# A change to a kernel

A Trainium2 kernel in Tile for eight cores. Each change is traced through the code before it is run; then its result is given, and at the end why.

## The inputs

From the reference program:

~~~python
D_MODEL = 2048
BATCH = 1
SEQ = 256
DEPTH = 1
HEAD_DIM = 128
N_HEADS_A = D_MODEL // (2 * HEAD_DIM)
N_KV_A = 2
N_HEADS_B = D_MODEL // (2 * HEAD_DIM)
N_KV_B = 2
N_HEADS = N_HEADS_A + N_HEADS_B
MIX_WIDTH = N_HEADS * HEAD_DIM
IDX_HEADS = 16
IDX_DIM = 64
TOPK_MAX = 256
WINDOW = 128
Q_BLOCK = 128
D_FF = 11 * D_MODEL // 4
CONV_WIDTH = 3
N_MOD = 6
EPS = 1e-6
NEG = -1e30
IN_WIDTH = (N_HEADS_A * HEAD_DIM + 2 * N_KV_A * HEAD_DIM + IDX_HEADS * IDX_DIM + IDX_DIM + IDX_HEADS
            + N_HEADS_B * HEAD_DIM + 2 * N_KV_B * HEAD_DIM)
kernel_name = "hymba_dsa_swa_sink_alibi_convffn_adaln"
_drawn_inputs = setup_float32
def setup_float32(seed: int = 0) -> dict:
    key = jax.random.key(0)
    ks = jax.random.split(key, 16)
    f32 = jnp.float32
    D = D_MODEL
    nrm = lambda k, shape, s: jax.random.normal(k, shape, f32) * s
    return {
        "x": nrm(ks[0], (BATCH, SEQ, D), 1.0),
        "c": nrm(ks[1], (BATCH, D), 1.0),
        "w_ada": nrm(ks[2], (DEPTH, D, N_MOD * D), 0.5 * D ** -0.5),
        "b_ada": nrm(ks[3], (DEPTH, N_MOD * D), 0.02),
        "g_mix": 1.0 + nrm(ks[4], (DEPTH, D), 0.02),
        "w_in": nrm(ks[5], (DEPTH, D, IN_WIDTH), D ** -0.5),
        "sinks": nrm(ks[6], (DEPTH, N_HEADS_B), 1.0),
        "w_o": nrm(ks[7], (DEPTH, MIX_WIDTH, D), MIX_WIDTH ** -0.5),
        "g_ffn": 1.0 + nrm(ks[8], (DEPTH, D), 0.02),
        "w_gate": nrm(ks[9], (DEPTH, D, D_FF), D ** -0.5),
        "w_up": nrm(ks[10], (DEPTH, D, D_FF), D ** -0.5),
        "conv_w": nrm(ks[11], (DEPTH, CONV_WIDTH, D_FF), CONV_WIDTH ** -0.5),
        "conv_b": nrm(ks[12], (DEPTH, D_FF), 0.02),
        "w_down": nrm(ks[13], (DEPTH, D_FF, D), D_FF ** -0.5),
        "g_final": 1.0 + nrm(ks[14], (D,), 0.02),
    }
def setup_float32(seed=0):
    import zlib
    import numpy as np
    out = dict(_drawn_inputs(seed))
    spreads = {}
    factors = {'g_mix': 3.582, 'sinks': 8.372, 'g_ffn': 8.0, 'conv_b': 23.875, 'g_final': 7.625}
    for name, (base, spread) in spreads.items():
        noise = np.random.default_rng([zlib.crc32(name.encode()), seed]).standard_normal(out[name].shape)
        drawn = base * np.exp(spread * noise) if base else spread * noise
        out[name] = __import__('jax').numpy.asarray(drawn.astype(out[name].dtype))
    for name, factor in factors.items():
        out[name] = (out[name] * factor).astype(out[name].dtype)
    return out
def setup_inputs():
    return {k: jnp.asarray(v).astype(jnp.bfloat16) for k, v in setup_float32(0).items()}
~~~

## The kernel

This version passes the check below.

~~~python
import ml_dtypes
import numpy as np
from concourse import mybir
import concourse.bass as bass
BF = mybir.dt.bfloat16
F32 = mybir.dt.float32
ALU = mybir.AluOpType
ACT = mybir.ActivationFunctionType
AX = mybir.AxisListType
ET = mybir.EngineType
CO = ("core_a", "core_b", "hbm")
GROUPS = [list(range(8))]
D = 2048
NEG = -1e30
EPS = 1e-6
PICKED = -3e38
QS = 128.0 ** -0.5
def input_shard_spec():
    return {
        "w_gate": (None, None, CO),
        "w_up": (None, None, CO),
        "w_down": (None, None, CO),
        "w_o": (None, None, CO),
    }
def _tables():
    bf = ml_dtypes.bfloat16
    slopes = (2.0 ** (-8.0 * np.arange(1, 17, dtype=np.float32) / 16)).astype(np.float32)
    sl = [slopes[0::2], slopes[1::2]]
    p = np.arange(128)
    ca = np.zeros((128, 160), np.float32)
    ca[:, :128] = np.eye(128)
    ca[p, 128 + p % 32] = 1.0
    cb = np.zeros((128, 768), np.float32)
    for br in range(2):
        for g in range(2):
            o = (br * 2 + g) * 128
            cb[p % 32, o + p] = 1.0
            s = sl[br][g * 4 + p // 32]
            for row in range(3):
                part = s.astype(bf).astype(np.float32)
                cb[32 + row, o + p] = part
                s = s - part
    for g in range(2):
        cb[g * 4 + p // 32, 512 + g * 128 + p] = 1.0
    per = np.zeros((8, 35, 2, 256), np.float32)
    st = np.zeros((8, 128, 2), np.float32)
    j = np.arange(256)
    for r in range(8):
        t = 32 * r + np.arange(32)
        dist = t[:, None] - j[None, :]
        per[r, :32, 0] = np.where(dist >= 0, 0.0, NEG)
        per[r, :32, 1] = np.where((dist >= 0) & (dist < 128), 0.0, NEG)
        per[r, 32:35] = j
        for g in range(2):
            st[r, :, g] = sl[1][g * 4 + p // 32] * t[p % 32]
    return ca.astype(bf), cb.astype(bf), per.reshape(8, 35, 512).astype(bf), st
def kernel(tc, ins, outs):
    with tc.manual_schedule(engines={ET.PE, ET.Activation, ET.DVE, ET.SP}):
        _body(tc, ins, outs)
def _body(tc, ins, outs):
    nc = tc.nc
    out = outs[0][0]
    ca_np, cb_np, per_np, st_np = _tables()
    ca_d = nc.inline_tensor(ca_np, name="tabca")
    cb_d = nc.inline_tensor(cb_np, name="tabcb")
    per_d = nc.inline_tensor(per_np, name="tabcore")
    st_d = nc.inline_tensor(st_np, name="tabslope")
    apid = nc.scalar.partition_id()
    vpid = nc.vector.partition_id()
    gpid = nc.gpsimd.partition_id()
    AG = ("repeat", "R p f -> S p R f")
    A2A = ("rearrange", "R p S f -> S p R f")
    def opened(n, shared):
        return tc.collective(replica_groups=GROUPS, shared_outs=shared, sems=n)
    def send(cc, sem, o, i, kind):
        inc = cc.remote_dma_broadcast_einops(o, i, remote_sem=sem, **{kind[0]: kind[1]})
        return inc, cc.last_trigger
    def after(inst, deps):
        for d in deps:
            tc.add_manual_dep(inst.ins, d.ins.name, mybir.DependencyInfo(mybir.DependencyClass.Sync, mybir.DependencyReason.DATA), reason="load order")
    def ld(o, i, deps=()):
        inst = nc.sync.dma_start(out=o, in_=i)
        after(inst, deps)
        return inst
    with (
        tc.sbuf_pool(name="w", bufs=1) as wp,
        tc.sbuf_pool(name="sb", bufs=1) as sb,
        tc.psum_pool(name="ps", bufs=8) as pp,
    ):
        def ps(dt=F32):
            n = 512 if dt == F32 else 1024
            return pp.tile([128, n], dt, name="ps", tag="ps")
        def pre_table(func):
            nc.scalar.activation(out=junk[:], in_=one[:], func=func)
        def warm(n, src=None):
            p = ps()
            for _ in range(n):
                nc.tensor.matmul(p[:, 0:512], lhsT=ca[:, 0:128], rhs=cb[:, 0:512] if src is None else src, start=True, stop=True)
        one = sb.tile([128, 1], F32, name="one")
        nc.vector.memset(one[:], 1.0)
        epst = sb.tile([128, 1], F32, name="epst")
        nc.vector.memset(epst[:], EPS)
        junk = sb.tile([128, 1], F32, name="junk")
        moda = sb.tile([128, 8, 3], F32, name="moda")
        shia = sb.tile([128, 8, 2], F32, name="shia")
        xTt = sb.tile([128, 16, 292], BF, name="xTt", tag="h", bufs=3)
        xTa = xTt[:].rearrange("p k c -> p (k c)")[:, 0:4096].rearrange("p (r k t) -> p r k t", r=8, k=16)
        xTav = xTa.rearrange("p r k t -> p r (k t)")
        qia = sb.tile([128, 8, 2, 32], BF, name="qia")
        qiav = qia[:].rearrange("p s h t -> p s (h t)")
        kxa = sb.tile([128, 8, 2, 32], BF, name="kxa")
        kxav = kxa[:].rearrange("p r e t -> p r (e t)")
        kva = sb.tile([128, 8, 256], BF, name="kva")
        qa = sb.tile([128, 8, 2, 32], BF, name="qa")
        qav = qa[:].rearrange("p s h t -> p s (h t)")
        oall = [sb.tile([128, 8, 256], BF, name=f"oa{br}") for br in range(2)]
        ya = [sb.tile([128, 8, 258], BF, name=f"ya{j}", tag="y4", bufs=2) for j in range(2)]
        sa = sb.tile([128, 8, 2], F32, name="sa")
        col1 = opened(12, [moda[:], shia[:], xTav, qiav, kxav, kva[:], qav, oall[0][:], oall[1][:], ya[0][:], ya[1][:], sa[:]])
        cc1 = col1.__enter__()
        free = list(cc1.sems)
        def post(o, i, kind):
            sem = free.pop(0)
            inc, trig = send(cc1, sem, o, i, kind)
            return sem, inc, o
        def arrive(*posts):
            for sem, inc, o in posts:
                cc1.wait_inc(sem, inc, acquire=[o])
        ca = sb.tile([128, 160], BF, name="ca")
        ld(ca[:], ca_d[:, :])
        cin = sb.tile([128, 16], BF, name="cin")
        ld(cin[:], ins["c"][0].rearrange("(p k) -> p k", k=16))
        pid = nc.sync.partition_id()
        pre_table(ACT.Exp)
        rows = sb.tile([14, 128], BF, name="rows")
        nc.scalar.dma_start(
            out=rows[0:12, :],
            in_=ins["b_ada"][0].rearrange("(m r j p) -> m r j p", m=6, r=8, j=2)[:, bass.ds(apid, 1), :, :],
        )
        nc.scalar.dma_start(out=rows[12:14, :], in_=ins["g_mix"][0][bass.ds(apid * 256, 256)].rearrange("(j p) -> j p", j=2))
        x32t = wp.tile([128, 16, 256], BF, name="x32", tag="wa", bufs=4)
        x32 = x32t[0:32].rearrange("p k c -> p (k c)")[:, 0:2048]
        ld(x32, ins["x"][0][bass.ds(pid * 32, 32), :])
        wada = ins["w_ada"][0].rearrange("(p k) (m n) -> p k m n", k=16, m=6)
        wa = {}
        def load_ada(m, deps=(), hs=(0, 1)):
            if 0 in hs:
                wa[m] = wp.tile([128, 16, 256], BF, name=f"wa{m}", tag="wa", bufs=4)
            for h in hs:
                ld(wa[m][:, h * 8:h * 8 + 8, :], wada[:, h * 8:h * 8 + 8, m, bass.ds(pid * 256, 256)], deps if h == hs[0] else ())
        load_ada(1)
        win = ins["w_in"][0].rearrange("(k p) n -> p k n", p=128)
        wqi = wp.tile([128, 16, 128], BF, name="wqi", tag="wqi")
        def load_qi(h, deps=()):
            ld(wqi[:, h * 8:h * 8 + 8, :], win[:, h * 8:h * 8 + 8, bass.ds(pid * 128 + 1536, 128)], deps)
        load_qi(0)
        load_qi(1)
        onesf = sb.tile([128, 128], F32, name="onesf")
        nc.vector.memset(onesf[:], 1.0)
        ones = sb.tile([128, 1], BF, name="ones")
        nc.vector.memset(ones[:], 1.0)
        ident = ca[:, 0:128]
        px0 = ps(BF)
        for k in range(16):
            nc.tensor.transpose(px0[:, k * 32:k * 32 + 32], x32[:, k * 128:k * 128 + 128], ident[0:32, 0:32])
        xs = sb.tile([128, 16, 32], BF, name="xs")
        nc.vector.tensor_copy(xs[:].rearrange("p k t -> p (k t)"), px0[:, 0:512])
        ce = sb.tile([128, 16], F32, name="ce")
        nc.scalar.activation(out=ce[:], in_=cin[:], func=ACT.Exp, scale=-1.0)
        nc.vector.tensor_scalar(out=ce[:], in0=ce[:], scalar1=1.0, scalar2=None, op0=ALU.add)
        nc.vector.reciprocal(out=ce[:], in_=ce[:])
        nc.vector.tensor_tensor(out=ce[:], in0=cin[:], in1=ce[:], op=ALU.mult)
        sc = sb.tile([128, 16, 2], BF, name="sc")
        nc.vector.tensor_copy(sc[:, :, 0], ce[:])
        nc.vector.tensor_tensor(out=sc[:, :, 1], in0=ce[:], in1=sc[:, :, 0], op=ALU.subtract)
        pre_table(ACT.Sqrt)
        vec = sb.tile([128, 18], F32, name="vec")
        identf = sb.tile([128, 128], F32, name="identf")
        self32 = sb.tile([128, 32], F32, name="self32")
        def ada_mm(m, hs=(0, 1), p=None):
            p = ps() if p is None else p
            for h in hs:
                for j in range(2):
                    for k in range(h * 8, h * 8 + 8):
                        nc.tensor.matmul(p[:, 2 * j:2 * j + 2], lhsT=wa[m][:, k, j * 128:j * 128 + 128], rhs=sc[:, k, :],
                                         start=(h + j + k == 0), stop=(k == 15), skip_group_check=True)
            return p
        def ada_out(p, m, dst, gain=None):
            q = sb.tile([128, 2, 2], F32, name="adq", bufs=2)
            nc.vector.tensor_copy(q[:].rearrange("p j c -> p (j c)"), p[:, 0:4])
            nc.vector.tensor_tensor(out=q[:, :, 0], in0=q[:, :, 0], in1=q[:, :, 1], op=ALU.add)
            last = nc.vector.tensor_tensor(out=(dst if gain is None else q[:, :, 1]), in0=q[:, :, 0], in1=vec[:, 2 * m:2 * m + 2], op=ALU.add)
            if gain is not None:
                last = nc.vector.scalar_tensor_tensor(out=dst, in0=q[:, :, 1], scalar=1.0, in1=vec[:, gain:gain + 2], op0=ALU.add, op1=ALU.mult)
            return last
        def ada(m, dst, gain=None):
            return ada_out(ada_mm(m), m, dst, gain)
        mod2 = sb.tile([128, 2], F32, name="mod2")
        WW = sb.tile([128, 16, 292], BF, name="WW", tag="h", bufs=3)
        mod = sb.tile([128, 3], F32, name="mod")
        nc.vector.memset(mod[:, 2:3], 0.0)
        nc.scalar.activation(out=WW[0:32].rearrange("p k c -> p (k c)")[:, 0:2048], in_=x32, func=ACT.Square, accum_out=mod[0:32, 2:3])
        p1 = ada_mm(1)
        pv = ps(BF)
        nc.tensor.transpose(pv[:, 0:14], rows[:], ident[0:14, 0:14])
        nc.vector.tensor_copy(vec[:, 0:14], pv[:, 0:14])
        lastm = ada_out(p1, 1, mod[:, 0:2], gain=12)
        pmod = post(moda[:], mod[:], AG)
        px = post(xTav, xs[:].rearrange("p k t -> p (k t)"), AG)
        nc.vector.tensor_copy(identf[:], ident)
        nc.vector.tensor_copy(self32[:], ca[:, 128:160])
        load_ada(0, [lastm])
        wki = wp.tile([128, 16, 80], BF, name="wki")
        ld(wki[:], win[:, :, 2560:2640])
        wkv = wp.tile([128, 16, 128], BF, name="wkv")
        def load_kv(h, deps=()):
            ld(wkv[:, h * 8:h * 8 + 8, :], win[:, h * 8:h * 8 + 8, bass.ds(pid * 128 + (pid // 4) * 2128 + 1024, 128)], deps)
        load_kv(0)
        warm(12, wa[1][:, 0:2, :])
        arrive(pmod)
        acol = moda[:, :, 0:2]
        def asc(k):
            return moda[:, k // 2, k % 2:k % 2 + 1]
        Wh, Wl = WW[:, :, 0:128], WW[:, :, 128:256]
        def whi(k):
            nc.scalar.activation(out=Wh[:, k, :], in_=wqi[:, k, :], func=ACT.Copy, scale=asc(k))
        def wlo(k):
            nc.vector.scalar_tensor_tensor(out=Wl[:, k, :], in0=wqi[:, k, :], scalar=asc(k), in1=Wh[:, k, :], op0=ALU.mult, op1=ALU.subtract)
        hT = sb.tile([128, 16, 292], BF, name="hT", tag="h", bufs=3)
        ALL = slice(0, 257)
        def hk(k):
            o = hT[:, k, 0:256].rearrange("p (r t) -> p r t", r=8)
            if k % 2 == 0:
                nc.scalar.activation(out=o, in_=xTa[:, :, k, :], func=ACT.Copy, scale=asc(k))
            else:
                nc.vector.tensor_scalar(out=o, in0=xTa[:, :, k, :], scalar1=asc(k), scalar2=None, op0=ALU.mult)
        pqi = ps()
        def mqi(k):
            for e, part in enumerate((Wh, Wl)):
                nc.tensor.matmul(pqi[:, 0:256], lhsT=part[:, k, :], rhs=xTa[:, :, k, :], start=(k == 0 and e == 0), stop=(k == 15 and e == 1))
        ho = sb.tile([128, 2, 16, 32], BF, name="ho")
        hof = sb.tile([128, 16, 32], F32, name="hof", tag="sq")
        rs8 = sb.tile([32, 8], F32, name="rs8")
        nc.scalar.activation(out=rs8[:], in_=moda[0:32, :, 2:3].rearrange("p r o -> p (r o)"), func=ACT.Sqrt, scale=1.0 / D, bias=epst[0:32, :])
        arrive(px)
        pss = ps()
        p0 = ps()
        rstd_b = sb.tile([128, 256], F32, name="rstd_b")
        for k in range(16):
            whi(k)
            wlo(k)
            mqi(k)
            if k == 7:
                nc.vector.reciprocal(out=rs8[:], in_=rs8[:])
                dss = sb.tile([32, 8, 32], F32, name="dss", tag="dss")
                nc.vector.tensor_tensor(out=dss[:], in0=self32[0:32].unsqueeze(1).broadcast_to([32, 8, 32]), in1=rs8[:].unsqueeze(2).broadcast_to([32, 8, 32]), op=ALU.mult)
                nc.vector.tensor_tensor(out=hof[:].rearrange("p (r j) t -> p r j t", j=2), in0=xs[:].rearrange("p (r j) t -> p r j t", j=2), in1=acol.unsqueeze(3).broadcast_to([128, 8, 2, 32]), op=ALU.mult)
            if k == 9:
                nc.tensor.matmul(pss[:, 0:256], lhsT=onesf[0:32, :], rhs=dss[:].rearrange("p r t -> p (r t)"), start=True, stop=True)
            if k == 10:
                ada_mm(0, (0,), p0)
            if k == 13:
                ada_mm(0, (1,), p0)
        nc.scalar.copy(out=ho[:, 0], in_=hof[:])
        nc.scalar.copy(out=rstd_b[:], in_=pss[:, 0:256])
        nc.vector.tensor_tensor(out=ho[:, 1], in0=hof[:], in1=ho[:, 0], op=ALU.subtract)
        lastm0 = ada_out(p0, 0, mod2[:])
        psh = post(shia[:], mod2[:], AG)
        qi = sb.tile([128, 256], F32, name="prj", bufs=3)
        nc.vector.tensor_tensor(out=qi[:], in0=pqi[:, 0:256], in1=rstd_b[:], op=ALU.mult)
        for k in range(8):
            hk(k)
        load_kv(1, [lastm0])
        wq = wp.tile([128, 16, 256], BF, name="wq", tag="wq")
        for h in range(2):
            ld(wq[:, h * 8:h * 8 + 8, :], win[:, h * 8:h * 8 + 8, bass.ds(pid * 256 + (pid // 4) * 1616, 256)])
        warm(3, wa[1][:, 0:2, :])
        pki = ps()
        for k in range(16):
            for e in range(2):
                nc.tensor.matmul(pki[0:80, 0:32], lhsT=wki[:, k, :], rhs=ho[:, e, k, :], start=(k == 0 and e == 0), stop=(k == 15 and e == 1))
        arrive(psh)
        shc = sb.tile([128, 16, 2], BF, name="shc")
        shf = shia[:].rearrange("p r j -> p (r j)")
        nc.vector.tensor_copy(shc[:, :, 0], shf)
        nc.vector.tensor_tensor(out=shc[:, :, 1], in0=shf, in1=shc[:, :, 0], op=ALU.subtract)
        pb = ps()
        for k in range(16):
            nc.tensor.matmul(pb[:, 0:2], lhsT=wqi[:, k, :], rhs=shc[:, k, :], start=(k == 0), stop=(k == 15))
        for k in range(16):
            nc.tensor.matmul(pki[0:80, 64:66], lhsT=wki[:, k, :], rhs=shc[:, k, :], start=(k == 0), stop=(k == 15), skip_group_check=True)
        for k in range(8, 16):
            hk(k)
        nc.vector.tensor_copy(hT[:, :, 256], shf)
        warm(2, wa[1][:, 0:2, :])
        def fin(p, n, scale=1.0, eng=nc.vector):
            c = sb.tile([128, 1], F32, name="bw", bufs=4)
            eng.tensor_scalar(out=c[0:n, :], in0=p[0:n, 256:257], scalar1=scale, scalar2=None, op0=ALU.mult)
            r = sb.tile([128, 256], F32, name="prj", bufs=3)
            eng.scalar_tensor_tensor(out=r[0:n, :], in0=p[0:n, 0:256], scalar=scale, in1=rstd_b[0:n, :], op0=ALU.mult, op1=ALU.mult)
            return c, r
        c = sb.tile([128, 1], F32, name="bw", bufs=4)
        nc.vector.tensor_reduce(out=c[:], in_=pb[:, 0:2], axis=AX.X, op=ALU.add)
        qis = sb.tile([128, 8, 2, 32], BF, name="qis")
        q3 = qi[:].rearrange("p (s t) -> p s t", s=8)
        half = [slice(0, 64), slice(64, 128)]
        kc = sb.tile([80, 33], F32, name="kc")
        kx = sb.tile([128, 2, 32], BF, name="kx")
        for h in range(2):
            hp = half[h]
            nc.scalar.activation(out=qis[hp, :, h, :], in_=q3[hp], func=ACT.Identity, bias=c[hp, :])
        nc.vector.tensor_reduce(out=kc[:, 0:1], in_=pki[0:80, 64:66], axis=AX.X, op=ALU.add)
        nc.vector.tensor_tensor(out=kc[:, 1:33], in0=pki[0:80, 0:32], in1=rstd_b[0:80, bass.ds(vpid * 32, 32)], op=ALU.mult)
        for h in range(2):
            nc.scalar.activation(out=kx[half[h], 0, :], in_=kc[0:64, 1:33], func=ACT.Identity, bias=kc[0:64, 0:1])
        for h in range(2):
            hp, lp = half[h], half[1 - h]
            nc.vector.scalar_tensor_tensor(out=qis[lp, :, h, :], in0=q3[hp], scalar=c[hp, :], in1=qis[hp, :, h, :], op0=ALU.add, op1=ALU.subtract)
        for h in range(2):
            lastq = nc.vector.scalar_tensor_tensor(out=kx[half[h], 1, :], in0=kc[0:64, 1:33], scalar=kc[0:64, 0:1], in1=kx[half[h], 0, :], op0=ALU.add, op1=ALU.subtract)
        pre_table(ACT.Exp)
        pqia = post(qiav, qis[:].rearrange("p s h t -> p s (h t)"), A2A)
        arrive(pqia, post(kxav, kx[:].rearrange("p e t -> p (e t)"), AG))
        wgu = wp.tile([128, 16, 1408], BF, name="wgu")
        wgv = ins["w_gate"][0].rearrange("(k p) n -> p k n", p=128)
        wuv = ins["w_up"][0].rearrange("(k p) n -> p k n", p=128)
        def load_gu(lo, hi, src, slo, deps=(), hs=(0, 1), n=8):
            for h in hs:
                ld(wgu[:, h * n:h * n + n, lo:hi], src[:, h * n:h * n + n, slo:slo + hi - lo], deps if h == hs[0] else ())
        per = sb.tile([35, 2, 256], BF, name="per")
        after(ld(per[:], per_d[:, :, :].rearrange("r p (b j) -> r p b j", b=2)[bass.ds(pid, 1)].rearrange("r p b j -> (r p) b j")), [lastq])
        rowsb = sb.tile([4, 128], BF, name="rowsb")
        ld(rowsb[0:2, :], ins["g_ffn"][0].rearrange("(r j p) -> r j p", r=8, j=2)[bass.ds(pid, 1)].rearrange("r j p -> (r j) p"))
        ld(rowsb[2:4, :], ins["g_final"].rearrange("(r j p) -> r j p", r=8, j=2)[bass.ds(pid, 1)].rearrange("r j p -> (r j) p"))
        cb = sb.tile([128, 768], BF, name="cb")
        ld(cb[:], cb_d[:, :])
        st = sb.tile([128, 2], F32, name="st")
        ld(st[:], st_d[bass.ds(pid, 1)].rearrange("r p g -> (r p) g"))
        sk = sb.tile([8, 1], BF, name="sk")
        ld(sk[:], ins["sinks"][0].rearrange("(h o) -> h o", o=1))
        cvr = sb.tile([4, 704], BF, name="cvr")
        ld(cvr[0:3, :], ins["conv_w"][0][:, bass.ds(pid * 704, 704)])
        ld(cvr[3:4, :], ins["conv_b"][:, bass.ds(pid * 704, 704)])
        wown = sb.tile([80, 2, 32], BF, name="wown")
        wsrc = kc[64:80, 1:33]
        nc.vector.tensor_scalar(out=wown[64:80, 0, :], in0=wsrc, scalar1=kc[64:80, 0:1], scalar2=None, op0=ALU.add)
        nc.vector.scalar_tensor_tensor(out=wown[64:80, 1, :], in0=wsrc, scalar=kc[64:80, 0:1], in1=wown[64:80, 0, :], op0=ALU.add, op1=ALU.subtract)
        pkv = ps()
        def kvmm(ks):
            for k in ks:
                nc.tensor.matmul(pkv[:, 0:257], lhsT=wkv[:, k, :], rhs=hT[:, k, ALL], start=(k == 0), stop=(k == 15))
        pqh = [ps(), ps()]
        def qmm(h, ks):
            for k in ks:
                nc.tensor.matmul(pqh[h][:, 0:257], lhsT=wq[:, k, h * 128:h * 128 + 128], rhs=hT[:, k, ALL], start=(k == 0), stop=(k == 15))
        kvmm(range(16))
        pw = ps()
        for e in range(2):
            nc.tensor.matmul(pw[0:32, 0:16], lhsT=wown[64:80, e, :], rhs=ca[64:80, 64:80], start=(e == 0), stop=(e == 1))
        qmm(0, range(16))
        c, kvf = fin(pkv, 128)
        kvs = sb.tile([128, 256], BF, name="kvs")
        lastkv = nc.scalar.activation(out=kvs[:], in_=kvf[:], func=ACT.Identity, bias=c[:])
        pkva = post(kva[:], kvs[:], AG)
        load_ada(2, [lastkv])
        wo = wp.tile([128, 16, 256], BF, name="wo")
        wov = ins["w_o"][0].rearrange("(k p) n -> p k n", p=128)
        ld(wo[:, 8:16, :], wov[:, 8:16, :])
        load_ada(4, (), (0,))
        wsel = sb.tile([128, 4], F32, name="wsel")
        for h in range(4):
            nc.vector.tensor_copy(wsel[h * 32:h * 32 + 32, :], pw[0:32, 0:16].rearrange("p (c h) -> p c h", h=4)[:, :, h])
        selw = sb.tile([128, 2, 32], F32, name="selw")
        for c4 in range(2):
            nc.vector.tensor_scalar(out=selw[:, c4, :], in0=self32[:], scalar1=wsel[:, 2 + c4:3 + c4], scalar2=None, op0=ALU.mult)
        psc = ps()
        nc.tensor.matmul(psc[0:32, 0:256], lhsT=ca[0:32, 0:32], rhs=per[0:32, 0, :], start=True, stop=False)
        sps = []
        for c4 in range(4):
            p = ps()
            qv = qia[:, 2 * c4:2 * c4 + 2, :, :]
            for e in range(2):
                nc.tensor.matmul(p[:, 0:256], lhsT=qv, rhs=kxa[:, :, e, :], start=(e == 0), stop=(e == 1))
            sps.append(p)
        rw = [sb.tile([128, 256], F32, name="rw", bufs=4) for _ in range(4)]
        nc.vector.tensor_scalar(out=rw[0][:], in0=sps[0][:, 0:256], scalar1=0.0, scalar2=wsel[:, 0:1], op0=ALU.max, op1=ALU.mult)
        for c4 in (1, 2, 3):
            nc.scalar.activation(out=rw[c4][:], in_=sps[c4][:, 0:256], func=ACT.Relu)
        nc.vector.scalar_tensor_tensor(out=rw[0][:], in0=rw[1][:], scalar=wsel[:, 1:2], in1=rw[0][:], op0=ALU.mult, op1=ALU.add)
        nc.tensor.matmul(psc[0:32, 0:256], lhsT=selw[:, 0, :], rhs=rw[2][:], start=False, stop=False)
        nc.tensor.matmul(psc[0:32, 0:256], lhsT=self32[:], rhs=rw[0][:], start=False, stop=False)
        nc.tensor.matmul(psc[0:32, 0:256], lhsT=selw[:, 1, :], rhs=rw[3][:], start=False, stop=True)
        qmm(1, range(16))
        work = sb.tile([32, 256], F32, name="work")
        m8 = sb.tile([32, 8, 8], F32, name="m8")
        def topk(rounds):
            for r in rounds:
                cur = psc[0:32, 0:256] if r == 0 else work[:]
                nc.vector.max(out=m8[:, r, :], in_=cur)
                nc.vector.match_replace(out=work[:], in_to_replace=m8[:, r, :], in_values=cur, imm_value=PICKED)
        qs = sb.tile([128, 8, 2, 32], BF, name="qs")
        def finq(p):
            raw = sb.tile([128, 258], F32, name="gs", bufs=2)
            nc.scalar.activation(out=raw[:, 0:257], in_=p[:, 0:257], func=ACT.Copy, scale=QS)
            nc.gpsimd.tensor_tensor(out=raw[:, 0:256], in0=raw[:, 0:256], in1=rstd_b[:], op=ALU.mult)
            return raw[:, 256:257], raw[:, 0:256]
        def qfin(h, c, qf):
            return nc.scalar.activation(out=qs[:, :, h, :], in_=qf.rearrange("p (s t) -> p s t", s=8), func=ACT.Identity, bias=c)
        f0 = finq(pqh[0])
        qfin(0, *f0)
        f1 = finq(pqh[1])
        lastqq = qfin(1, *f1)
        arrive(pkva, post(qav, qs[:].rearrange("p s h t -> p s (h t)"), A2A))
        load_ada(4, [lastqq], (1,))
        ld(wo[:, 0:8, :], wov[:, 0:8, :])
        load_ada(3)
        vn = sb.tile([128, 2, 2, 2, 128], BF, name="vn")
        for br in (1, 0):
            p = ps(BF)
            for g in range(2):
                for i in range(2):
                    o = (g * 2 + i) * 128
                    nc.tensor.transpose(p[:, o:o + 128], kva[:, br * 4 + 2 + g, i * 128:i * 128 + 128], ident)
            nc.scalar.copy(out=vn[:, br].rearrange("p g i d -> p (g i d)"), in_=p[:, 0:512])
        mv = sb.tile([128, 8], F32, name="mv")
        psk = ps()
        for g in range(2):
            nc.tensor.matmul(psk[:, g:g + 1], lhsT=cb[0:8, 512 + g * 128:512 + g * 128 + 128], rhs=sk[:], start=True, stop=True)
        sink = sb.tile([128, 2], F32, name="sink")
        topk(range(0, 4))
        nc.vector.tensor_tensor(out=sink[:], in0=psk[:, 0:2], in1=st[:], op=ALU.add)
        pvb = ps(BF)
        nc.tensor.transpose(pvb[:, 0:4], rowsb[:], ident[0:4, 0:4])
        nc.scalar.copy(out=vec[:, 14:18], in_=pvb[:, 0:4])
        xT = sb.tile([128, 2, 256], F32, name="xT", tag="xT")
        for j in range(2):
            nc.scalar.copy(out=xT[:, j].rearrange("p (r o t) -> p r o t", r=8, o=1), in_=xTa[:, :, bass.ds(apid * 2 + j, 1), :])
        p2a = ada_mm(2)
        osend, lg, P, PT, nms, dens, pts = {}, {}, {}, {}, {}, {}, {}
        for br in range(2):
            osend[br] = sb.tile([128, 8, 32], BF, name=f"os{br}")
        ON = [(br, g) for br in (1, 0) for g in range(2)]
        mb = sb.tile([32, 256], BF, name="mb")
        def logits(br, g):
            R0 = br * 4 + g * 2
            nc.tensor.matmul(lg[br, g], lhsT=qa[:, R0:R0 + 2, :, :], rhs=kva[:, br * 4 + g, :], start=False, stop=(br == 1))
        def lconst(br, g):
            lg[br, g] = ps()[:, 0:256]
            o = (br * 2 + g) * 128
            nc.tensor.matmul(lg[br, g], lhsT=cb[0:35, o:o + 128], rhs=per[0:35, br, :], start=True, stop=False)
        def picked(g):
            nc.tensor.matmul(lg[0, g], lhsT=cb[0:32, g * 128:g * 128 + 128], rhs=mb[:], start=False, stop=True)
        def rowmax(br, g):
            nm = nms[br, g] = sb.tile([128, 1], F32, name="nm", bufs=4)
            nc.vector.tensor_reduce(out=nm[:], in_=lg[br, g], axis=AX.X, op=ALU.max, negate=(br == 0))
        def exps(br, g):
            nm = nms[br, g]
            if br == 1:
                nc.vector.tensor_scalar(out=nm[:], in0=nm[:], scalar1=sink[:, g:g + 1], scalar2=-1.0, op0=ALU.max, op1=ALU.mult)
            P[br, g] = sb.tile([128, 256], BF, name="P", bufs=4)
            den = sb.tile([128, 2], F32, name="den", bufs=4)
            nc.scalar.activation(out=P[br, g][:], in_=lg[br, g], func=ACT.Exp, bias=nm[:], accum_out=den[:, 0:1])
            if br == 1:
                nc.scalar.activation(out=den[:, 1:2], in_=sink[:, g:g + 1], func=ACT.Exp, bias=nm[:])
            dens[br, g] = den
        def norm(br, g):
            den = dens[br, g]
            if br == 1:
                nc.vector.tensor_tensor(out=den[:, 0:1], in0=den[:, 0:1], in1=den[:, 1:2], op=ALU.add)
            nc.vector.reciprocal(out=den[:, 0:1], in_=den[:, 0:1])
        def scalep(br, g):
            nc.vector.tensor_scalar(out=P[br, g][:], in0=P[br, g][:], scalar1=dens[br, g][:, 0:1], scalar2=None, op0=ALU.mult)
        def turn(br, g):
            pts[br, g] = ps(BF)
            for i in range(2):
                nc.tensor.transpose(pts[br, g][:, i * 128:i * 128 + 128], P[br, g][:, i * 128:i * 128 + 128], ident)
        def ptcopy(br, g):
            PT[br, g] = sb.tile([128, 2, 128], BF, name="PT", bufs=4)
            o, i = PT[br, g][:].rearrange("p i c -> p (i c)"), pts[br, g][:, 0:256]
            if br == 1:
                nc.scalar.copy(out=o, in_=i)
            else:
                nc.vector.tensor_copy(o, i)
        def values(br, g):
            po = ps()
            for i in range(2):
                nc.tensor.matmul(po[:, 0:128], lhsT=vn[:, br, g, i, :], rhs=PT[br, g][:, i, :], start=(i == 0), stop=(i == 1))
            return nc.scalar.copy(out=osend[br][:, g * 4:g * 4 + 4, :].rearrange("p h t -> p (h t)"), in_=po[:, 0:128])
        warm(3)
        for br, g in ON:
            lconst(br, g)
        warm(1)
        for br, g in ON:
            logits(br, g)
        topk(range(4, 7))
        rowmax(1, 0)
        cur7 = work[:]
        nc.vector.max(out=m8[:, 7, :], in_=cur7)
        rowmax(1, 1)
        nc.vector.match_replace(out=work[:], in_to_replace=m8[:, 7, :], in_values=cur7, imm_value=PICKED)
        exps(1, 0)
        exps(1, 1)
        warm(6)
        p4a = ada_mm(4)
        lastmb = nc.vector.tensor_scalar(out=mb[:], in0=work[:], scalar1=-2e38, scalar2=NEG, op0=ALU.is_gt, op1=ALU.mult)
        for g in range(2):
            picked(g)
        warm(1)
        norm(1, 0)
        rowmax(0, 0)
        exps(0, 0)
        scalep(1, 0)
        turn(1, 0)
        rowmax(0, 1)
        exps(0, 1)
        norm(1, 1)
        scalep(1, 1)
        turn(1, 1)
        warm(2)
        for g in range(2):
            ptcopy(1, g)
        for g in range(2):
            norm(0, g)
            scalep(0, g)
            turn(0, g)
            if g == 0:
                for b in range(2):
                    values(1, b)
                warm(1)
        poB = post(oall[1][:], osend[1][:].rearrange("p h t -> p (h t)"), AG)
        for g in range(2):
            ptcopy(0, g)
        for g in range(2):
            lasto = values(0, g)
        poA = post(oall[0][:], osend[0][:].rearrange("p h t -> p (h t)"), AG)
        load_gu(0, 256, wgv, 0, [lastmb], (0,), 4)
        p3a = ada_mm(3)
        warm(4)
        arrive(poB, poA)
        pre_table(ACT.Sqrt)
        load_gu(0, 256, wgv, 0, [lasto], (1,), 4)
        load_gu(0, 256, wgv, 0, (), (1,))
        load_gu(768, 1024, wuv, 0, (), (0,))
        ada_out(p2a, 2, mv[:, 0:2])
        ada_out(p4a, 4, mv[:, 2:4], gain=14)
        ada_out(p3a, 3, mv[:, 4:6])
        x1 = sb.tile([128, 2, 256], F32, name="x1")
        ys = sb.tile([128, 2, 258], BF, name="ys")
        sq = sb.tile([128, 2, 256], BF, name="sq", tag="sq")
        pm = [ps(), ps()]
        def mixmm(j, br):
            for h in range(8):
                nc.tensor.matmul(
                    pm[j][:, 0:256], lhsT=wo[:, br * 8 + h, j * 128:j * 128 + 128],
                    rhs=oall[br][:].rearrange("p r (h t) -> p r h t", h=8)[:, :, h, :],
                    start=(br == 1 and h == 0), stop=(br == 0 and h == 7))
        mixmm(0, 1)
        mixmm(1, 1)
        for j in range(2):
            nc.vector.tensor_copy(ys[:, j, 256:258], mv[:, 4 + j:5 + j].broadcast_to([128, 2]))
        s1 = sb.tile([128, 2], F32, name="s1")
        py = []
        for j in range(2):
            mixmm(j, 0)
            nc.vector.scalar_tensor_tensor(out=x1[:, j, :], in0=pm[j][:, 0:256], scalar=mv[:, j:j + 1], in1=xT[:, j, :], op0=ALU.mult, op1=ALU.add)
            nc.vector.tensor_scalar(out=ys[:, j, 0:256], in0=x1[:, j, :], scalar1=mv[:, 2 + j:3 + j], scalar2=None, op0=ALU.mult)
            nc.scalar.activation(out=sq[:, j, :], in_=x1[:, j, :], func=ACT.Square)
            py.append(post(ya[j][:], ys[:, j, :], AG))
        p = ps()
        for i in range(2):
            for j in range(2):
                nc.tensor.matmul(p[:, i:i + 1], lhsT=sq[:, j, i * 128:i * 128 + 128], rhs=ones[:], start=(j == 0), stop=(j == 1))
        lasts = nc.vector.tensor_copy(s1[:], p[:, 0:2])
        py.append(post(sa[:], s1[:], AG))
        arrive(*py)
        col1.__exit__(None, None, None)
        load_gu(768, 1024, wuv, 0, [lasts], (1,))
        load_gu(256, 704, wgv, 256, (), range(4), 4)
        load_gu(1024, 1408, wuv, 256, (), range(4), 4)
        load_gu(704, 768, wuv, 640)
        wd = []
        wdv = ins["w_down"][0].rearrange("(r q) n -> q r n", r=8)
        def load_wd(f, deps=()):
            if f % 2 == 0:
                wd.append(wp.tile([128, 2, 8, 256], BF, name=f"wd{f // 2}", tag="wa", bufs=4))
            lo = 0 if f < 5 else 64
            ld(wd[f // 2][lo:128, f % 2], wdv[f * 128:f * 128 + 128 - lo], deps)
        PARTS = [(0, 128), (128, 64), (192, 64)]
        aall = []
        for f in range(6):
            if f % 2 == 0:
                ab = sb.tile([128, 16, 292], BF, name=f"aa{f // 2}", tag="h", bufs=3)
            aall.append(ab[:].rearrange("p k c -> p (k c)")[:, f % 2 * 2048:f % 2 * 2048 + 2048].rearrange("p (r t) -> p r t", r=8))
        nc.vector.memset(aall[5][0:64], 0.0)
        faq = wp.tile([128, 2, 8, 256], BF, name="faq", tag="wq")
        fah = wp.tile([128, 8, 256], BF, name="fah", tag="wqi")
        fa = [faq[:, 0], faq[0:64, 1], fah[0:64]]
        fs, s3, sa3 = [], [], []
        for n, (t0, w) in enumerate(PARTS):
            fs.append(sb.tile([w, 256], BF, name=f"fs{n}"))
            s3.append(sb.tile([w, 1], F32, name=f"s3{n}"))
            sa3.append(sb.tile([w, 8, 1], F32, name=f"sa3{n}"))
        col2 = opened(12, aall[0:5] + [aall[5][64:128]] + [x[:] for x in sa3] + fa)
        cc2 = col2.__enter__()
        free2 = list(cc2.sems)
        def post2(o, i, kind):
            sem = free2.pop(0)
            inc, trig = send(cc2, sem, o, i, kind)
            return sem, inc, o
        def arrive2(*posts):
            for sem, inc, o in posts:
                cc2.wait_inc(sem, inc, acquire=[o])
        cvt = sb.tile([128, 6, 5], F32, name="cvt")
        pc = ps(BF)
        for f in range(6):
            w = 128 if f < 5 else 64
            nc.tensor.transpose(pc[0:w, f * 4:f * 4 + 4], cvr[:, f * 128:f * 128 + w], ident[0:4, 0:4])
        nc.vector.tensor_copy(cvt[:, 0:5, 0:4], pc[:, 0:20].rearrange("p (f c) -> p f c", c=4))
        nc.vector.tensor_copy(cvt[0:64, 5, 0:4], pc[0:64, 20:24])
        nc.vector.tensor_reduce(out=cvt[:, 0:5, 4], in_=cvt[:, 0:5, 0:3], axis=AX.X, op=ALU.add)
        nc.vector.tensor_reduce(out=cvt[0:64, 5, 4:5], in_=cvt[0:64, 5, 0:3], axis=AX.X, op=ALU.add)
        def gu(p, col, j):
            for R in range(8):
                nc.tensor.matmul(p[:, 0:258], lhsT=wgu[:, 2 * R + j, col:col + 128], rhs=ya[j][:, R, :], start=(j == 0 and R == 0), stop=(j == 1 and R == 7))
        rb = sb.tile([128, 256], F32, name="rb")
        pa, lasta = [], []
        def epilogue(f, pg, pu):
            w = 128 if f < 5 else 64
            gs = sb.tile([128, 258], F32, name="gs", bufs=2)
            bt = sb.tile([128, 2], F32, name="bt", bufs=2)
            nc.vector.tensor_tensor(out=gs[0:w, 2:258], in0=pg[0:w, 0:256], in1=rb[0:w, :], op=ALU.mult)
            nc.vector.tensor_scalar(out=gs[0:w, 0:2], in0=pg[0:w, 256:258], scalar1=-1.0, scalar2=None, op0=ALU.mult)
            nc.vector.tensor_scalar(out=bt[0:w, 0:1], in0=pg[0:w, 256:257], scalar1=cvt[0:w, f, 4:5], scalar2=cvt[0:w, f, 3:4], op0=ALU.mult, op1=ALU.add)
            cv = sb.tile([128, 256], F32, name="cv", bufs=2)
            nc.scalar.activation(out=cv[0:w, :], in_=gs[0:w, 2:258], func=ACT.Identity, scale=cvt[0:w, f, 2:3], bias=bt[0:w, 0:1])
            us = sb.tile([128, 256], F32, name="us", bufs=2)
            nc.vector.tensor_tensor(out=us[0:w, :], in0=pu[:, 0:256], in1=rb[128 - w:128, :], op=ALU.mult)
            nc.vector.tensor_copy(bt[0:w, 1:2], pu[:, 256:257])
            nc.vector.scalar_tensor_tensor(out=cv[0:w, :], in0=gs[0:w, 1:257], scalar=cvt[0:w, f, 1:2], in1=cv[0:w, :], op0=ALU.mult, op1=ALU.add)
            nc.vector.scalar_tensor_tensor(out=cv[0:w, :], in0=gs[0:w, 0:256], scalar=cvt[0:w, f, 0:1], in1=cv[0:w, :], op0=ALU.mult, op1=ALU.add)
            sg = sb.tile([128, 256], F32, name="sg", bufs=2)
            nc.scalar.activation(out=sg[0:w, :], in_=cv[0:w, :], func=ACT.Silu)
            at = sb.tile([128, 256], BF, name=f"a{f}") if f < 5 else a5
            lo = 128 - w
            lasta.append(nc.vector.scalar_tensor_tensor(out=at[lo:128, :], in0=us[0:w, :], scalar=bt[0:w, 1:2], in1=sg[0:w, :], op0=ALU.add, op1=ALU.mult))
            pa.append(post2(aall[f][lo:128], at[lo:128, :], AG))
        pgu = {}
        for f in range(2):
            pgu[f] = (ps(), ps())
        warm(5)
        for b in range(2):
            for j in range(2):
                for f in range(2):
                    gu(pgu[f][b], b * 768 + f * 128, j)
            if b == 0:
                tot = sb.tile([128, 2], F32, name="tot")
                nc.vector.tensor_reduce(out=tot[:], in_=sa[:].rearrange("p r i -> p i r"), axis=AX.X, op=ALU.add)
                nc.scalar.activation(out=tot[:], in_=tot[:], func=ACT.Sqrt, scale=1.0 / D, bias=epst[:])
                nc.vector.reciprocal(out=tot[:], in_=tot[:])
                dg = sb.tile([128, 2, 128], F32, name="dg", tag="dss")
                nc.vector.tensor_tensor(out=dg[:], in0=identf[:].unsqueeze(1).broadcast_to([128, 2, 128]), in1=tot[:].unsqueeze(2).broadcast_to([128, 2, 128]), op=ALU.mult)
                pr = ps()
                nc.tensor.matmul(pr[:, 0:256], lhsT=onesf[:], rhs=dg[:].rearrange("p i t -> p (i t)"), start=True, stop=True)
                nc.scalar.copy(out=rb[:], in_=pr[:, 0:256])
                pre_table(ACT.Silu)
        for f in range(2):
            epilogue(f, pgu[f][0], pgu[f][1][:, :])
        load_wd(0, [lasta[0]])
        load_wd(1)
        load_wd(2, [lasta[1]])
        load_wd(3)
        a5 = sb.tile([128, 256], BF, name="a5")
        def tile_mm(col):
            p = ps()
            for j in range(2):
                gu(p, col, j)
            return p
        pg = {f: tile_mm(f * 128) for f in (2, 3)}
        for f in (2, 3):
            epilogue(f, pg[f], tile_mm(768 + f * 128)[:, :])
        load_wd(4, [lasta[2]])
        nc.vector.memset(wd[2][0:64, 1], 0.0)
        load_wd(5, [lasta[3]])
        p4 = tile_mm(512)
        epilogue(4, p4, tile_mm(768 + 512)[:, :])
        p5 = tile_mm(640)
        epilogue(5, p5, p5[64:128, :])
        pre_table(ACT.Sqrt)
        load_ada(5, [lasta[4]], (0,))
        load_ada(5, [lasta[5]], (1,))
        x2 = sb.tile([128, 2, 256], F32, name="x2", tag="xT")
        sq2 = sb.tile([128, 2, 256], BF, name="sq2", tag="sq")
        xg = sb.tile([128, 2, 256], BF, name="xg")
        fo = wp.tile([128, 2, D], BF, name="fo", tag="wa", bufs=4)
        fov = [fo[:, 0, :], fo[0:64, 1, :], fo[64:128, 1, :]]
        def down(p, n, fr):
            t0, w = PARTS[n]
            for f in fr:
                for R in range(8):
                    for j in range(2):
                        nc.tensor.matmul(p[:, j * w:j * w + w], lhsT=wd[f // 2][:, f % 2, R, j * 128:j * 128 + 128], rhs=aall[f][:, R, t0:t0 + w],
                                         start=(f + R + j == 0), stop=(f == 5 and R == 7), skip_group_check=True)
        def resid(n, p2):
            t0, w = PARTS[n]
            tk = slice(t0, t0 + w)
            for j in range(2):
                nc.vector.scalar_tensor_tensor(out=x2[:, j, tk], in0=p2[:, j * w:j * w + w], scalar=mv[:, 6 + j:7 + j], in1=x1[:, j, tk], op0=ALU.mult, op1=ALU.add)
            for j in range(2):
                nc.scalar.activation(out=sq2[:, j, tk], in_=x2[:, j, tk], func=ACT.Square)
                nc.vector.tensor_scalar(out=xg[:, j, tk], in0=x2[:, j, tk], scalar1=vec[:, 16 + j:17 + j], scalar2=None, op0=ALU.mult)
        def owner(n):
            t0, w = PARTS[n]
            tk = slice(t0, t0 + w)
            p = ps()
            for j in range(2):
                nc.tensor.matmul(p[0:w, 0:1], lhsT=sq2[:, j, tk], rhs=ones[:], start=(j == 0), stop=(j == 1))
            pf = ps(BF)
            for j in range(2):
                nc.tensor.transpose(pf[0:w, j * 128:j * 128 + 128], xg[:, j, tk], ident)
            nc.vector.tensor_copy(s3[n][:], p[0:w, 0:1])
            nc.vector.tensor_copy(fs[n][:], pf[0:w, 0:256])
        r3 = [sb.tile([128, 1], F32, name=f"r3{n}") for n in range(3)]
        def rnorm(n):
            w = PARTS[n][1]
            r = r3[n][0:w, :]
            nc.vector.tensor_reduce(out=r, in_=sa3[n][:].rearrange("p r o -> p (r o)"), axis=AX.X, op=ALU.add)
            nc.scalar.activation(out=r, in_=r, func=ACT.Sqrt, scale=1.0 / D, bias=epst[0:w, :])
            nc.vector.reciprocal(out=r, in_=r)
        def store(n, cols, act=False):
            t0, w = PARTS[n]
            o = fov[n][:, cols]
            i = fa[n].rearrange("p r c -> p (r c)")[:, cols]
            if act:
                nc.scalar.activation(out=o, in_=i, func=ACT.Copy, scale=r3[n][0:w, :])
            else:
                nc.vector.tensor_scalar(out=o, in0=i, scalar1=r3[n][0:w, :], scalar2=None, op0=ALU.mult)
            (nc.scalar if act else nc.sync).dma_start(out=out[t0:t0 + w, cols], in_=o)
        def gather(n):
            return post2(sa3[n][:], s3[n][:], AG), post2(fa[n], fs[n][:], AG)
        pd = [ps() for _ in range(3)]
        arrive2(*pa)
        down(pd[0], 0, range(4))
        down(pd[1], 1, range(4))
        down(pd[0], 0, [4])
        down(pd[2], 2, range(4))
        down(pd[0], 0, [5])
        ada(5, mv[:, 6:8])
        resid(0, pd[0])
        down(pd[1], 1, range(4, 6))
        resid(1, pd[1])
        owner(0)
        g0 = gather(0)
        down(pd[2], 2, [4])
        owner(1)
        g1 = gather(1)
        down(pd[2], 2, [5])
        arrive2(*g0)
        rnorm(0)
        resid(2, pd[2])
        owner(2)
        g2 = gather(2)
        lo, hi = slice(0, 1024), slice(1024, 2048)
        store(0, lo, True)
        arrive2(*g1)
        rnorm(1)
        store(0, hi)
        store(1, lo)
        store(1, hi)
        arrive2(*g2)
        rnorm(2)
        store(2, slice(0, 768))
        store(2, slice(1536, 2048), True)
        store(2, slice(768, 1536))
        col2.__exit__(None, None, None)
~~~

## The check

Each version is built for the chip and then run in the instruction-level simulator with its race detector on. The run must end, and the outputs must be finite and agree with the reference within bounds. A version can fail by a data race, a semaphore race, a deadlock, NaN or inf, wrong values, a read of memory that it has not written, or a refusal by the build. The simulator fills memory that was never written with NaN and refuses most reads of bytes that still belong to an earlier tile. Tile gives a tile its slot at its first write; tiles of one tag take their slots in the order in which the code first writes them, while other ready work may be reordered; a deadlock over slots is found when the kernel is built. The race detector takes semaphore waits and drains, with what follows from them, as order. Queue order serves between TensorE's matmuls and transposes, except in the row-tile case below; on another engine it does not order a compute instruction's write after an earlier compute instruction's read, whatever the distance. It also counts as data races, when nothing orders them, two engines on one PSUM bank and 32-partition quadrant, reads included; two matmuls from different row tiles of one tiling mode into one bank and quadrant; and two Pool instructions in which different Q7 cores both read or both write the same 16 partitions, the cores being counted from each operand's start partition. A wait on an engine's compute instruction covers its earlier compute instructions. Most reads of SBUF or PSUM bytes last written under another tensor's name are refused, padding included.

## Change 1, to the kernel above

~~~diff
--- before.py
+++ after.py
@@ -685,9 +685,12 @@
         epilogue(4, p4, tile_mm(768 + 512)[:, :])
         p5 = tile_mm(640)
         epilogue(5, p5, p5[64:128, :])
-        pre_table(ACT.Sqrt)
-        load_ada(5, [lasta[4]], (0,))
-        load_ada(5, [lasta[5]], (1,))
+        load_ada(5, [lasta[4]])
+        gfin = sb.tile([128, 4], F32, name="gfin")
+        nc.vector.tensor_scalar(out=gfin[:, 0:2], in0=vec[:, 16:18], scalar1=D ** 0.5, scalar2=None, op0=ALU.mult)
+        x1g = [sb.tile([128, 256], F32, name="prj", bufs=3) for _ in range(2)]
+        for j in range(2):
+            nc.vector.tensor_scalar(out=x1g[j][:], in0=x1[:, j, :], scalar1=gfin[:, j:j + 1], scalar2=None, op0=ALU.mult)
         x2 = sb.tile([128, 2, 256], F32, name="x2", tag="xT")
         sq2 = sb.tile([128, 2, 256], BF, name="sq2", tag="sq")
         xg = sb.tile([128, 2, 256], BF, name="xg")
@@ -704,28 +707,28 @@
             t0, w = PARTS[n]
             tk = slice(t0, t0 + w)
             for j in range(2):
+                nc.vector.scalar_tensor_tensor(out=xg[:, j, tk], in0=p2[:, j * w:j * w + w], scalar=gfin[:, 2 + j:3 + j], in1=x1g[j][:, tk], op0=ALU.mult, op1=ALU.add)
+            for j in range(2):
                 nc.vector.scalar_tensor_tensor(out=x2[:, j, tk], in0=p2[:, j * w:j * w + w], scalar=mv[:, 6 + j:7 + j], in1=x1[:, j, tk], op0=ALU.mult, op1=ALU.add)
             for j in range(2):
                 nc.scalar.activation(out=sq2[:, j, tk], in_=x2[:, j, tk], func=ACT.Square)
-                nc.vector.tensor_scalar(out=xg[:, j, tk], in0=x2[:, j, tk], scalar1=vec[:, 16 + j:17 + j], scalar2=None, op0=ALU.mult)
         def owner(n):
             t0, w = PARTS[n]
             tk = slice(t0, t0 + w)
+            pf = ps(BF)
+            for j in range(2):
+                nc.tensor.transpose(pf[0:w, j * 128:j * 128 + 128], xg[:, j, tk], ident)
             p = ps()
             for j in range(2):
                 nc.tensor.matmul(p[0:w, 0:1], lhsT=sq2[:, j, tk], rhs=ones[:], start=(j == 0), stop=(j == 1))
-            pf = ps(BF)
-            for j in range(2):
-                nc.tensor.transpose(pf[0:w, j * 128:j * 128 + 128], xg[:, j, tk], ident)
+            nc.vector.tensor_copy(fs[n][:], pf[0:w, 0:256])
             nc.vector.tensor_copy(s3[n][:], p[0:w, 0:1])
-            nc.vector.tensor_copy(fs[n][:], pf[0:w, 0:256])
         r3 = [sb.tile([128, 1], F32, name=f"r3{n}") for n in range(3)]
         def rnorm(n):
             w = PARTS[n][1]
             r = r3[n][0:w, :]
             nc.vector.tensor_reduce(out=r, in_=sa3[n][:].rearrange("p r o -> p (r o)"), axis=AX.X, op=ALU.add)
-            nc.scalar.activation(out=r, in_=r, func=ACT.Sqrt, scale=1.0 / D, bias=epst[0:w, :])
-            nc.vector.reciprocal(out=r, in_=r)
+            nc.gpsimd.tensor_scalar(out=r, in0=r, scalar1=D * EPS, scalar2=-0.5, op0=ALU.add, op1=ALU.pow)
         def store(n, cols, act=False):
             t0, w = PARTS[n]
             o = fov[n][:, cols]
@@ -736,36 +739,38 @@
                 nc.vector.tensor_scalar(out=o, in0=i, scalar1=r3[n][0:w, :], scalar2=None, op0=ALU.mult)
             (nc.scalar if act else nc.sync).dma_start(out=out[t0:t0 + w, cols], in_=o)
         def gather(n):
-            return post2(sa3[n][:], s3[n][:], AG), post2(fa[n], fs[n][:], AG)
+            return post2(fa[n], fs[n][:], AG), post2(sa3[n][:], s3[n][:], AG)
         pd = [ps() for _ in range(3)]
         arrive2(*pa)
-        down(pd[0], 0, range(4))
-        down(pd[1], 1, range(4))
+        for f in range(4):
+            for n in range(3):
+                down(pd[n], n, [f])
         down(pd[0], 0, [4])
-        down(pd[2], 2, range(4))
+        down(pd[1], 1, [4])
+        ada(5, mv[:, 6:8])
+        nc.vector.tensor_tensor(out=gfin[:, 2:4], in0=gfin[:, 0:2], in1=mv[:, 6:8], op=ALU.mult)
         down(pd[0], 0, [5])
-        ada(5, mv[:, 6:8])
         resid(0, pd[0])
-        down(pd[1], 1, range(4, 6))
+        down(pd[1], 1, [5])
         resid(1, pd[1])
+        down(pd[2], 2, [4])
         owner(0)
         g0 = gather(0)
-        down(pd[2], 2, [4])
+        down(pd[2], 2, [5])
         owner(1)
         g1 = gather(1)
-        down(pd[2], 2, [5])
-        arrive2(*g0)
-        rnorm(0)
         resid(2, pd[2])
         owner(2)
         g2 = gather(2)
         lo, hi = slice(0, 1024), slice(1024, 2048)
-        store(0, lo, True)
+        arrive2(*g0)
+        rnorm(0)
+        store(0, lo)
+        store(0, hi)
         arrive2(*g1)
         rnorm(1)
-        store(0, hi)
         store(1, lo)
-        store(1, hi)
+        store(1, hi, True)
         arrive2(*g2)
         rnorm(2)
         store(2, slice(0, 768))
~~~

### Trace

1. Hunks in order.
 - Hunk 1: drops `pre_table(ACT.Sqrt)`; merges the two `load_ada(5, ...)` calls into one with dep `lasta[4]`; adds `gfin` [128,4] F32 and two `x1g` tiles under name `prj` (bufs=3).
 - Hunk 2: `resid` writes `xg` from PSUM and `x1g`, ahead of `x2`; `owner` swaps the order of the `pf` and `p` banks and their copies; `rnorm` replaces Sqrt and reciprocal with a Pool add and pow.
 - Hunk 3: `gather` posts `fa` before `sa3`; the `down` order is interleaved over `pd[0..2]`; `ada(5)` moves earlier; `gfin[:, 2:4]` is written; all posts precede `arrive2(*g0)`; `store(0, lo)` moves to DVE and `store(1, hi)` to ACT.

2. `load_ada(5, [lasta[4]])`: default `hs=(0, 1)` contains 0, so `wa[5]` is created, and both halves are loaded. Only h=0 carries the dep; h=1 follows in the SP order. Is the lost `lasta[5]` dep a needed order? Tag `wa` tiles in write order are x32, wa1, wa0, wa2, wa4, wa3, wd0, wd1, wd2, wa5, fo. With four slots, wa5 needs one that x32, wa1, wa0, wa2, wa4 or wa3 held. The last of those, wa3, was read by `p3a = ada_mm(3)`, long before. The dep only paced the load; nothing in a5's data enters wa5.

3. `fo` is the eleventh `wa` tile and needs a slot from wd0, wd1, wd2 or wa5. Its first write is now DVE's `store(0, lo)`. Can that wait close a cycle? wd0 is read by `down` at f=0 and 1 for n=0, 1, 2, wd2 last by `down(pd[2], 2, [5])`, and wa5 by `ada_mm(5)`. All stand on PE before `owner(2)`, and nothing PE runs waits on a store. Whichever slot is given, it is released.

4. `prj` tiles: `qi`, the `r` of the single `fin(pkv, 128)`, then `x1g[0]`, `x1g[1]`. `finq` uses tag `gs`, so there are four in all. `x1g[0]` takes slot 3; `x1g[1]` needs qi's slot, whose last readers are the `qis` writes before `pqia`. Shapes all equal [128,256] F32. After that nothing of tag `prj` is allocated, so both live through `resid(2)`. Closed. SBUF growth is `gfin`, 16 bytes per partition before padding.

5. Who writes `gfin` before it is read? Columns 0:2 are written from `vec[:, 16:18]`, filled by `nc.scalar.copy(out=vec[:, 14:18], ...)`; `rowsb[2:4]` is g_final, so columns 16:18 are g_final. Columns 2:4 are written by `tensor_tensor(out=gfin[:, 2:4], in0=gfin[:, 0:2], in1=mv[:, 6:8])`, after `ada(5, mv[:, 6:8])` on the same in-order DVE and before `resid(0)`. The Trainium skill's VectorE page warns that a same-engine read after write needs a semaphore; these are tracked tiles, for which Tile emits it. Closed.

6. `resid(n)`: the new instruction has `in0` in PSUM, `in1=x1g[j][:, tk]` in SBUF, scalar [128,1] F32 and output bf16 SBUF. One PSUM tensor input only, which the Trainium skill's PSUM page allows VectorE. All start at partition 0, so no quadrant mismatch. `x1` was written in the mix stage and is still alive. For n=2, `tk` is 192:256 and `p2[:, 64:128]` is the j=1 block; both `p2` blocks are 64 wide, as `down` wrote them.

7. The arithmetic: before, `xg = x2*g` with x2 = p2*m + x1, and r3 = 1/sqrt(S/D + eps). Now `x1g = x1*g*sqrt(D)`, `gfin[2:4] = g*sqrt(D)*m`, so xg = sqrt(D)*g*x2. And `(S + D*EPS)^-0.5` = D^-0.5 * (S/D + eps)^-0.5. The product equals the old one. Magnitude is 45.25 times larger, with bf16 range ample and one rounding as before. `sq2` still comes from unscaled `x2`, so S is right. Every core does the same scale, so gathered `fa` is uniform.

8. Pool instruction: `nc.gpsimd.tensor_scalar(out=r, in0=r, scalar1=D * EPS, scalar2=-0.5, add, pow)`. Operands are SBUF F32 [w,1] from partition 0, no PSUM, immediate scalars. Input is a sum of squares plus 0.002048, positive, so pow is finite. In place and element by element, one core per 16 partitions, so no core crosses another's partitions. The Trainium skill does not say whether Pool's form of `pow` is refused; that is the residual doubt. `r` comes from DVE and goes to DVE and ACT, cross-engine edges Tile tracks.

9. PSUM groups: `start=(f + R + j == 0)` fires only at f=0, R=0, j=0. First trips: f=0 writes pd[0] with start, then pd[1], then pd[2], each a separate `ps` tile and bank, so no start clears another's bits. Block j=1 finds clear bits and overwrites. Middle: f=2 adds to each. pd[0] gets 4, then 5; pd[1] gets 4, then 5; pd[2] gets 4 after `resid(1)`, and 5 after `owner(0)`. Does any n miss an f? pd[0]: 0-3, 4, 5. pd[1]: 0-3, 4, 5. pd[2]: 0-3, 4, 5. The stop at f=5, R=7 precedes each `resid`. Complete.

10. PSUM slots: three pd plus the `ada` tile makes 4; each `owner` adds two. `owner(0)` follows `resid(0)`, which releases pd[0]; copies release the others. Even with nothing released before `owner(1)`, 3+1+2+2 = 8. `owner(2)` needs slots from pd[0] and the `ada` tile, both read on DVE before `resid(2)`. No cycle. DVE reads pd[0] while PE writes pd[1]: different banks.

11. `owner` swap: `pf` transposes read `xg`, whose writes end before `sq2`; `p` reads `sq2` from ACT. The copies go to `fs[n]`, then `s3[n]`, both before `gather(n)`. Both posts read written bytes.

12. Semaphores: col2 has 12; six `pa`, then 2+2+2 for the gathers. The swapped order hands another sem to each payload, but all cores run the same code, and the tuple keeps sem, inc and destination together. Each is waited once.

13. Could cores wait on each other? g0, g1 and g2 are now all posted before `arrive2(*g0)`. No post reads `r3` or a store's output; g2 needs only `resid(2)`/`owner(2)`. Pool's pow waits on DVE's reduce, which waits on g0's arrival; g0 needs nothing after it. No cycle, even if Pool work is reordered.

14. Stores: n=0 lo, hi on DVE; n=1 lo on DVE, hi on ACT; n=2 as before. Columns 0:2048 of every part are covered, and `fo` regions are disjoint. `store(1, hi, True)` reads `faq[0:64, 1]` and `r3[1][0:64]` on ACT after `arrive2(*g1)`. Copy needs no Sqrt set. Removing `pre_table` is only timing: the Trainium skill's ScalarE page says loads are placed before activations that need them.

15. Forecast: no fault was found. The riskiest new access is Pool's pow on `r3`, closed by the DVE reduce before it and its SBUF F32 operands; next is `gfin[:, 2:4]`, closed by its write ahead of `resid(0)`. The version should pass, with builder legality of Pool pow the remaining doubt.

Verdict before the run: it passes the check (chance of passing: 87 in 100).

### Result

The version was refused by the build.

~~~text
AssertionError: tensor_scalar on nc.gpsimd: op0=add and op1=pow must each be one of bypass, add, subtract, mult, max, min, is_equal, is_gt, is_ge, is_le, is_lt, the Pool engine's TENSOR_SCALAR op set (neuron-cc: NCC_IXCG966 "Instruction engine check failed (Pool)"; a bit-vector op pair is a Vector-engine-only form there, NCC_IBIR766). not_equal and the bit-vector ops run on nc.vector.tensor_scalar; divide, pow, mod and abs_max on neither engine's tensor_scalar
~~~

## Trying a fix

The message refuses a Pool `tensor_scalar` whose `op0=add` and `op1=pow` are not both in its listed set. `add` is listed; `pow` is not, and the message says that neither engine's `tensor_scalar` takes it. The only such call is the one that the change put in `rnorm`, so moving it to `nc.vector` would be refused too. No other printed line uses `pow`. A repair has to supply (S + D*EPS)^-0.5, since `gfin` now carries `D ** 0.5` into `xg`. Restoring the old `scale=1.0 / D` with `epst` would leave the output sqrt(D), about 45, times too large. Adding `D * EPS` on DVE, then taking Sqrt on ACT and the reciprocal on DVE, gives exactly that factor. It needs no new tile and keeps the scaled gains, the early `xg` and the new post order.

~~~diff
--- before.py
+++ after.py
@@ -729,5 +729,7 @@
             r = r3[n][0:w, :]
             nc.vector.tensor_reduce(out=r, in_=sa3[n][:].rearrange("p r o -> p (r o)"), axis=AX.X, op=ALU.add)
-            nc.gpsimd.tensor_scalar(out=r, in0=r, scalar1=D * EPS, scalar2=-0.5, op0=ALU.add, op1=ALU.pow)
+            nc.vector.tensor_scalar(out=r, in0=r, scalar1=D * EPS, scalar2=None, op0=ALU.add)
+            nc.scalar.activation(out=r, in_=r, func=ACT.Sqrt)
+            nc.vector.reciprocal(out=r, in_=r)
         def store(n, cols, act=False):
             t0, w = PARTS[n]
~~~

All three instructions have forms that the passing kernel uses, and Tile orders their accesses to `r3`. ACT reaches each Sqrt after the squares of `resid(2)`, and no post waits on it, so no cycle forms. The Sqrt table is loaded before its use although `pre_table` is gone. No space is added. The remaining risk is a fault that the early refusal hid: SBUF is nearly full beside the new `gfin`, and the reordered `down` groups have not yet run. Chance of passing: 88 in 100.

The patched version passed the check.

The run confirms that the `rnorm` lines cure the fault, that the `D ** 0.5` scaling with `D * EPS` agrees with the reference, and that `gfin` fits in SBUF. The patched version was not run on a chip. It gives up the root on Pool: Sqrt is back on ACT, with an add and a reciprocal on DVE. The factor could instead be dropped from `gfin`, with `scale=1.0 / D` and `epst` restored.

## Why change 1 failed

An engine's `tensor_scalar` accepts only the ops of that engine's set, and both of its ops must be members. The build's message is the source of the rule; operand shapes, memories and values play no part in it. Before the change, `rnorm` kept clear of it by taking the root with an `ACT.Sqrt` activation and inverting it with `nc.vector.reciprocal`, neither of which is a `tensor_scalar`.

On a chip. The build refuses this version, so no program exists and nothing reaches a chip.

The trace in hindsight. Step 8 went wrong. It met the deciding line and left the legality of the op as "the residual doubt", and step 15 still forecast a pass. Memory, dtype and partitions were checked, while the legality of the operation itself was left open and given too little weight. The printed code offered a warning: no other instruction uses `ALU.pow`, the passing kernel's only Pool compute instruction is a `tensor_tensor` multiply in `finq`, and every reciprocal root there goes through `ACT.Sqrt` and `reciprocal`. That made refusal a live outcome, though the op list itself appears only in the message.

Step 7's algebra holds, and the patched version rests on it, since it keeps the scaled `gfin` and adds `D * EPS` before the root.

Step 10's count holds. The sum 3+1+2+2 is 8, and the step gives the two further tiles of `owner(2)` the slots of `pd[0]` and the `ada` tile, which are read earlier. The patched version keeps the reordered `down` and `gather` code, and it passed.

To carry over. When a change moves arithmetic to an engine's `tensor_scalar`, check each `op0` and `op1` against that engine's permitted set as well as operand memory and dtype; `pow` is in neither Pool's nor VectorE's. An op that no passing instruction uses should weigh against a pass.
